# A change to a kernel

A Trainium2 kernel in Tile. Each change is traced through the code before it is run; then its result is given, and at the end why.

## The inputs

From the reference program:

~~~python
D_MODEL = 1024
BATCH = 1
SEQ = 256
DEPTH = 1
PLE_DIM = 256
D_CONF = D_MODEL // 2
D_SC = D_MODEL // 2
N_GROUPS_CONF = 8
N_GROUPS_SC = 8
CONF_KERNEL = 31
SC_KERNEL = 3
FFN_KERNEL = 3
D_FF = 2816
EPS = 1e-6
W_IN_COLS = 2 * D_CONF + 3 * D_SC + 2 * D_MODEL
HEAD_DIM = 64
SWA_Q_HEADS = 8
SWA_KV_HEADS = 2
SWA_GROUP = SWA_Q_HEADS // SWA_KV_HEADS
WINDOW = 128
DIFF_HEADS = 4
DIFF_V_DIM = 2 * HEAD_DIM
SWA_WIDTH = SWA_Q_HEADS * HEAD_DIM
DIFF_WIDTH = DIFF_HEADS * DIFF_V_DIM
MIX_WIDTH = SWA_WIDTH + DIFF_WIDTH
QA_COLS = SWA_Q_HEADS * HEAD_DIM
KA_COLS = SWA_KV_HEADS * HEAD_DIM
VA_COLS = SWA_KV_HEADS * HEAD_DIM
QB_COLS = DIFF_HEADS * 2 * HEAD_DIM
KB_COLS = DIFF_HEADS * 2 * HEAD_DIM
VB_COLS = DIFF_HEADS * DIFF_V_DIM
IN_COLS = QA_COLS + KA_COLS + VA_COLS + QB_COLS + KB_COLS + VB_COLS
Q_BLOCK = 128
D_FF_2 = 4 * D_MODEL
CONV_WIDTH = 3
_drawn_inputs = setup_inputs
def setup_inputs(seed=0):
    out = dict(first_inputs(seed))
    for name, value in second_inputs(seed + 1).items():
        if name != "x":
            out[name + "_2"] = value
    return out
def setup_inputs(seed=0):
    import zlib
    import numpy as np
    out = dict(_drawn_inputs(seed))
    spreads = {}
    factors = {'b_gate': 8.0,
     'ln_a_b': 4.768,
     'conv_f_b': 4.076,
     'g_ple': 5.335,
     'diff_lq1_2': 6.161,
     'diff_lk1_2': 5.218,
     'conv_b_2': 3.421,
     'diff_lq2_2': 64.0,
     'diff_lk2_2': 64.0}
    for name, (base, spread) in spreads.items():
        noise = np.random.default_rng([zlib.crc32(name.encode()), seed]).standard_normal(out[name].shape)
        drawn = base * np.exp(spread * noise) if base else spread * noise
        out[name] = __import__('jax').numpy.asarray(drawn.astype(out[name].dtype))
    for name, factor in factors.items():
        out[name] = (out[name] * factor).astype(out[name].dtype)
    return out
~~~

## The kernel

This version passes the check below. Parts that the changes do not touch are left out, as marked.

~~~python
import heapq
import math
from contextlib import ExitStack
import numpy as np
import concourse.bass as bass
import concourse.tile as tile
from concourse import mybir
from concourse._compat import with_exitstack
from concourse.masks import make_identity
F32 = mybir.dt.float32
F32R = mybir.dt.float32r
AF = mybir.ActivationFunctionType
ALU = mybir.AluOpType
AX = mybir.AxisListType
P = 128
T = 256
DM = 1024
EPS = 1e-6
NEG = -1.0e37
LAMBDA_INIT = 0.8 - 0.6 * math.exp(0.0)
GROUP = 8
def _alibi(n):
    def pow2(m):
        start = 2.0 ** (-8.0 / m)
        return [start ** (i + 1) for i in range(m)]
    if math.log2(n).is_integer():
        s = pow2(n)
    else:
        c = 2 ** int(math.floor(math.log2(n)))
        s = pow2(c) + pow2(2 * c)[0::2][: n - c]
    return [float(v) for v in np.array(sorted(s, reverse=True), dtype=np.float32)]
SLOPES = _alibi(12)
QA_PERM = [h * 64 + d for c in range(4) for h in (c, c + 4) for d in range(64)]
LAG1, LAG2 = 4, 6
def _blocks(name, ms, ks):
    return [(name, k, m) for k in ks for m in ms]
def _order():
    o = {}
    r8 = range(8)
    o["a"] = _blocks("w_in", (0, 4, 1, 5, 2, 6, 3, 7), r8)
    for c in range(0, 16, 2):
        o["gate", c] = _blocks("w_in", (20 + c,), r8) + _blocks("w_in", (21 + c,), r8)
    for c in range(4):
        o["sc", c] = (
            _blocks("w_in", (12 + c,), r8) + _blocks("w_in", (16 + c,), r8) + _blocks("w_in", (8 + c,), r8)
        )
    for n, nk in (("w_ple", 2), ("w_b_out", 4), ("w_a_out", 4), ("w_o", 8)):
        for j in range(0, 8, 2):
            o[n, j] = _blocks(n, (j,), range(nk)) + _blocks(n, (j + 1,), range(nk))
            if n in ("w_o", "w_b_out") and j == 2:
                o[n, 0] = _blocks(n, range(4), range(nk))
                del o[n, 2]
    def ffn(up, down, n, lag, first, whole):
        o[up, 0] = _blocks(up, [m for j in range(first) for m in (j, n + j)], r8)
        for j in range(first, n):
            o[up, j] = _blocks(up, (j,), r8) + _blocks(up, (n + j,), r8)
            if j >= lag:
                o[down, j - lag] = _blocks(down, r8, (j - lag,))
        for k in range(n - lag, n):
            o[down, k] = _blocks(down, r8, (k,))
    ffn("w_up", "w_down", 22, LAG1, 2, False)
    o["w_ple_gate", 0] = _blocks("w_ple_gate", range(4), r8)
    for j in (4, 6):
        o["w_ple_gate", j] = _blocks("w_ple_gate", (j,), r8) + _blocks("w_ple_gate", (j + 1,), r8)
    o["qa"] = _blocks("w_in_2", (0, 4, 1, 2), r8)
    o["qc"] = _blocks("w_in_2", (3,), r8)
    for k in r8:
        o["v", k] = _blocks("w_in_2", (5, 14, 15, 16, 17), (k,))
    for h in range(4):
        o["qk", h] = _blocks("w_in_2", (6 + h,), r8) + _blocks("w_in_2", (10 + h,), r8)
    for k in r8:
        o["w_out_2", k] = _blocks("w_out_2", r8, (k,))
    ffn("w_up_2", "w_down_2", 32, LAG2, 4, True)
    return o
ORDER = _order()
def _groups():
    groups, cur = [], []
    for key, blocks in ORDER.items():
        sizes = None
        if key in ("a", ("w_down_2", 0)) or key[0] == "v":
            assert not cur
        if key == "a":
            sizes = [2, 2, 4]
        if key[0] == "v":
            sizes = [5]
        for b in blocks:
            cur.append(b)
            if len(cur) == (sizes[0] if sizes else GROUP):
                groups.append(cur)
                cur = []
                if sizes:
                    sizes.pop(0)
    return groups
GROUPS = _groups()
NBLK = sum(len(g) for g in GROUPS)
VECS = [
    ("g_mix", 8), ("b_gate", 16), ("conv_a_w", 4 * 31), ("conv_a_b", 4), ("ln_a_g", 4),
    ("ln_a_b", 4), ("conv_b_w", 3 * 4), ("g_ffn", 8), ("conv_f_w", 3 * 22), ("conv_f_b", 22),
    ("g_ple", 8), ("g_final", 8), ("attn_pre_g_2", 8), ("swa_out_g_2", 4),
    ("diff_subln_g_2", 1), ("attn_post_g_2", 8), ("ffn_pre_g_2", 8), ("conv_w_2", 3 * 64),
    ("conv_b_2", 64), ("ffn_post_g_2", 8), ("swa_sinks_2", 8),
    ("diff_lq1_2", 64), ("diff_lk1_2", 64), ("diff_lq2_2", 64), ("diff_lk2_2", 64),
]
VOFF = {}
_o = 0
for _n, _w in VECS:
    VOFF[_n] = _o
    _o += _w
NV = _o
def _dist():
    q = np.arange(P)[:, None]
    k = np.arange(P)[None, :]
    diag = np.where(q >= k, q - k, -NEG).astype(np.float32)
    prev = (q + P - k).astype(np.float32)
    prev_w = np.where(q + P - k < 128, prev, -NEG).astype(np.float32)
    return np.ascontiguousarray(
        np.stack([np.concatenate([diag, prev_w, diag], 1), np.concatenate([diag, prev, diag], 1)], 1)
    )
ACT_SETS = (AF.Sigmoid, AF.Silu, AF.Gelu_apprx_tanh, AF.Exp)
class Plan:
    def __init__(self):
        self.clock = dict.fromkeys(("pe", "dve", "act", "pool", "dma"), 0.0)
        self.written, self.read = {}, {}
        self.now, self.heap, self.waiting, self.n, self.busy = 0.0, [], [], 0, False
        self.fill = {"dve": [], "act": []}
        self.table, self.by = None, {}
    def at(self, tiles):
        return max([self.written.get(t.tensor.name, 0.0) for t in tiles], default=0.0)
    def op(self, eng, cost, outs, ins):
        names = [t.tensor.name for t in outs]
        start = max(self.clock[eng], self.at(ins) + (0.08 if eng == "pe" else 0.0))
        for n in names:
            start = max(start, self.read.get(n, 0.0))
            if eng != "pe" and self.by.get(n) != eng:
                start = max(start, self.written.get(n, 0.0))
        end = start + cost
        self.clock[eng] = end
        lat = {"pe": 0.2, "dma": 1.9}.get(eng, 0.13)
        for n in names:
            self.written[n] = end + lat
            self.by[n] = eng
        for t in ins:
            self.read[t.tensor.name] = max(self.read.get(t.tensor.name, 0.0), end)
        if eng == "pe":
            self.now = max(self.now, end)
        return end
    def spawn(self, gen):
        try:
            y = next(gen)
        except StopIteration:
            return
        if callable(y):
            self.waiting.append((y, gen))
        elif isinstance(y, str):
            self.fill[y].append(gen)
        else:
            self.n += 1
            at = self.now + y if isinstance(y, (int, float)) else self.at(y) - 0.15
            heapq.heappush(self.heap, (at, self.n, gen))
    def _ready(self):
        moved = True
        while moved:
            moved = False
            for i, (c, g) in enumerate(self.waiting):
                if c():
                    del self.waiting[i]
                    self.spawn(g)
                    moved = True
                    break
    def _idle(self, limit):
        for e, gens in self.fill.items():
            if gens and self.clock[e] < limit:
                return e
        return None
    def work(self, until=0.0):
        if self.busy:
            return
        self.busy = True
        self._ready()
        while True:
            limit = max(self.now, until)
            if self.heap and self.heap[0][0] <= limit:
                at, _, g = heapq.heappop(self.heap)
                self.now = max(self.now, at)
                self.spawn(g)
            else:
                e = self._idle(limit + 0.1)
                if e is None:
                    break
                self.now = max(self.now, min(until, self.clock[e]))
                self.spawn(self.fill[e].pop(0))
            self._ready()
        self.busy = False
    def until(self, cond):
        self.busy = True
        self._ready()
        while not cond():
            e = self._idle(self.heap[0][0] if self.heap else math.inf)
            if e is None:
                at, _, g = heapq.heappop(self.heap)
                self.now = max(self.now, at)
                self.spawn(g)
            else:
                self.now = max(self.now, self.clock[e])
                self.spawn(self.fill[e].pop(0))
            self._ready()
        self.busy = False
class Engine:
    def __init__(self, plan, name, eng):
        self.plan, self.name, self.eng = plan, name, eng
    def __getattr__(self, op):
        f = getattr(self.eng, op)
        def call(*args, **kw):
            r = f(*args, **kw)
            out = kw["out"] if "out" in kw else args[0]
            outs = [out] + [kw[k] for k in ("accum_out",) if k in kw]
            rest = list(args[0 if "out" in kw else 1 :]) + [kw[k] for k in kw if k not in ("out", "accum_out")]
            ins = [a for a in rest if hasattr(a, "tensor")]
            self.plan.op(self.name, self.cost(op, out, ins, args, kw), outs, ins)
            return r
        return call
    def cost(self, op, out, ins, args, kw):
        n = math.prod(out.shape[1:])
        p = sum(1 for a in ins if math.prod(a.shape[1:]) == 1)
        if self.name == "pe":
            if op == "transpose":
                return 0.107
            if ins[0].tensor.dtype == F32R:
                return 0.0025 + n / 2400
            return 0.215 if n < 3 else n / 600
        if self.name == "act":
            c = (0.053 if ins[0].tensor.name[:2] == "ps" else 0.095) + 0.00083 * n + 0.095 * p + (0.1 if "accum_out" in kw else 0.0)
            func = args[2] if op == "activation" else None
            if func in ACT_SETS and func != self.plan.table:
                self.plan.table = func
                c += 1.28
            return c
        if self.name == "pool":
            if kw.get("op") == ALU.pow:
                return 0.07 + 0.28 * n
            return 0.14 + 0.00213 * n
        if self.name == "dma":
            return 0.1 + 128 * 4 * n / 360e3
        if op == "tensor_reduce":
            n = math.prod(ins[0].shape[1:])
        if op == "reciprocal":
            return 0.07 + 0.0063 * n
        if op == "tensor_scalar" and ins[0].tensor.name[:2] != "ps":
            return 0.11 + 0.00053 * n
        return 0.067 + 0.00105 * n + (0.06 if op == "scalar_tensor_tensor" and p else 0.0)
@with_exitstack
def block_kernel(ctx: ExitStack, tc: tile.TileContext, w, xT, pT, vec, dist, gpost, out):
    nc = tc.nc
    plan = Plan()
    V, S, G, TE, D = (
        Engine(plan, n, e)
        for n, e in (
            ("dve", nc.vector), ("act", nc.scalar), ("pool", nc.gpsimd), ("pe", nc.tensor), ("dma", nc.sync)
        )
    )
    cpool = ctx.enter_context(tc.tile_pool(name="cpool", bufs=1))
    wpool = ctx.enter_context(tc.tile_pool(name="wpool", bufs=3))
    ap = ctx.enter_context(tc.tile_pool(name="ap", bufs=1))
    ps = ctx.enter_context(tc.tile_pool(name="ps", bufs=8, space=bass.MemoryType.PSUM))
    ctx.enter_context(tc.manual_schedule())
    uid = [0]
    def nm(s):
        uid[0] += 1
        return f"{s}{uid[0]}"
    class Bank:
        def __init__(self):
            self.t = ps.tile([P, 512], F32, tag="ps", name=nm("ps"))
            self.open = False
        def __getitem__(self, k):
            return self.t[k]
        def half(self, i):
            return self.t[:, i * T : (i + 1) * T]
        def pair(self):
            return self.t.rearrange("p (a t) -> p a t", a=2)
        def first(self):
            r = not self.open
            self.open = True
            return r
    NC = 79
    def cf():
        return ap.tile([P, T], F32, tag="c", name=nm("cf"), bufs=NC)
    def cr():
        return ap.tile([P, T], F32R, tag="c", name=nm("cr"), bufs=NC)
    def pair():
        return ap.tile([P, 2, T], F32, tag="pair", name=nm("pair"), bufs=10)
    def small(n, tag="small", bufs=12):
        return ap.tile([P, n], F32, tag=tag, name=nm(tag), bufs=bufs)
    raw, split = {}, {}
    offs = [0]
    for g in GROUPS:
        offs.append(offs[-1] + len(g))
    nload, nsplit, pos = [0], [0], [0, 0]
    LEAD, HL = 4, 6
    pool_lo = [0]
    def ring(tag, i, bufs, dtype):
        t = wpool.tile([P, GROUP * P], dtype, tag=tag, name=f"{tag}{i}", bufs=bufs)
        names[tag, i] = t.tensor.name
        old = names.pop((tag, i - bufs), None)
        plan.read[t.tensor.name] = plan.read.get(old, 0.0)
        return t
    names = {}
    EARLY, LAST2 = 4, 4
    WARMA, WARMB = 8, 14
    POOL_LO, PL1, PL2, LIVE = 8, 0, 0, 4
    def load_to(g):
        while nload[0] <= min(g, len(GROUPS) - 1):
            i = nload[0]
            n = len(GROUPS[i])
            t = ring("raw", i, 4, F32)
            src = w[offs[i] * P * P : offs[i + 1] * P * P].rearrange("(p f) -> p f", p=P)
            D.dma_start(out=t[:, : n * P], in_=src)
            raw[i] = t
            nload[0] += 1
    def split_task(i):
        n = len(GROUPS[i]) * P
        t = raw.pop(i)
        yield [t]
        hi = ring("hi", i, HL, F32R)
        S.copy(hi[:, :n], t[:, :n])
        yield [hi]
        lo = ring("lo", i, HL, F32R)
        e = G if pool_lo[0] and i % 8 < pool_lo[0] else V
        e.tensor_tensor(lo[:, :n], t[:, :n], hi[:, :n].bitcast(F32), op=ALU.subtract)
        split[i] = (hi, lo)
        if i >= 4:
            load_to(i + 4)
    def split_to(g):
        while nsplit[0] <= min(g, len(GROUPS) - 1):
            load_to(nsplit[0])
            plan.spawn(split_task(nsplit[0]))
            nsplit[0] += 1
    def block(b, n=1):
        g, i = pos
        if i == 0:
            split_to(g + LEAD)
            if g not in split:
                plan.until(lambda: g in split)
        assert GROUPS[g][i] == b, (GROUPS[g][i], b)
        hi, lo = split[g]
        r = (hi[:, i * P : (i + n) * P], lo[:, i * P : (i + n) * P])
        i += n
        if i == len(GROUPS[g]):
            split.pop(g)
            g, i = g + 1, 0
        pos[0], pos[1] = g, i
        return r
    def mmul(o, lhsT, rhs, first, last, cost=None):
        TE.matmul(o, lhsT=lhsT, rhs=rhs, start=first, stop=last, skip_group_check=True)
    def run(key, dst, xs, lastk, hook=None):
        for n, b in enumerate(ORDER[key]):
            _, k, m = b
            if hook:
                hook(n, k)
            if xs[k] is None:
                plan.until(lambda: xs[k] is not None)
            wh, wl = block(b)
            xh, xl = xs[k]
            plan.work(plan.at((wh, wl, xh, xl)))
            bank, i = dst[m]
            o = bank.half(i)
            mmul(o, wh, xh, bank.first(), False)
            mmul(o, wh, xl, False, False)
            mmul(o, wl, xh, False, k == lastk)
    vt = cpool.tile([P, NV], F32, name="vt")
    gm = cpool.tile([P, 8], F32, name="gm")
    x = [cf() for _ in range(8)]
    D.dma_start(out=gm, in_=vec[:, VOFF["g_mix"] : VOFF["g_mix"] + 8])
    D.dma_start(out=x[0], in_=xT[0])
    load_to(2)
    D.dma_start(out=x[1], in_=xT[1])
    load_to(3)
    ident = cpool.tile([P, P], F32, name="ident")
    make_identity(nc, ident)
    ones = cpool.tile([P, P], F32, name="ones")
    G.memset(ones, 1.0)
    ones512 = cpool.tile([P, P], F32, name="ones512")
    G.memset(ones512, 1.0 / 512)
    means = {}
    for d in (1024, 512, 128):
        m = cpool.tile([P, 1], F32, name=f"mean{d}")
        G.memset(m, 1.0 / d)
        means[d] = m
    mh = cpool.tile([P, 8], F32, name="mh")
    G.memset(mh, -0.5)
    dt = cpool.tile([P, 2, 3 * P], F32, name="dt")
    def preload(func):
        S.activation(small(1, "pre", 1), mh[:, :1], func)
    pt = [None, None]
    def vec1(name, i):
        return vt[:, VOFF[name] + i : VOFF[name] + i + 1]
    def split_task2(src, store, i):
        hi, lo = cr(), cr()
        S.copy(hi, src)
        yield [hi]
        V.tensor_tensor(lo, src, hi.bitcast(F32), op=ALU.subtract)
        store[i] = hi, lo
    def lo_scaled(src, hi, scale, store, i, s=None):
        yield [hi]
        lo = cr()
        V.scalar_tensor_tensor(lo, src, scale, hi.bitcast(F32), op0=ALU.mult, op1=ALU.subtract)
        store[i] = hi, lo
        if s is not None:
            plan.spawn(s.later(src))
    class Sum:
        def __init__(self, n, eng=None):
            self.acc, self.left, self.eng = None, n, eng or G
        def add(self, t):
            if self.acc is None:
                self.acc = t
            else:
                n = cf()
                self.eng.tensor_tensor(n, self.acc, t, op=ALU.add)
                self.acc = n
            self.left -= 1
        def square(self, src, **kw):
            t = cf()
            S.activation(t, src, AF.Square, **kw)
            self.add(t)
        def later(self, src, **kw):
            yield "act"
            self.square(src, **kw)
        def done(self):
            return self.left == 0
        def mean(self, q, d, col=0):
            for h in range(2):
                TE.matmul(
                    q[:, col + h : col + h + 1], lhsT=self.acc[:, h * P : (h + 1) * P], rhs=means[d],
                    start=True, stop=True,
                )
    def rstd(src, n, add=None):
        v = small(n)
        V.tensor_scalar(v, src, EPS, None, op0=ALU.add)
        r = small(n)
        G.tensor_tensor(r, v, mh[:, :n], op=ALU.pow)
        return r
    def spread_mm(q, r2):
        for h in range(2):
            TE.matmul(
                q[:, h * P : (h + 1) * P], lhsT=r2[:, h : h + 1].to_broadcast([P, P]), rhs=ident,
                start=True, stop=True,
            )
    def norm_task(s, d, box, keep=True):
        yield s.done
        yield [s.acc]
        q = Bank()
        s.mean(q, d)
        yield [q.t]
        r = rstd(q[:, :2], 2)
        yield [r]
        spread_mm(q[:, T:], r)
        if keep:
            yield [q.t]
            o = cf()
            S.copy(o, q[:, T:])
            box[0] = o
        else:
            box[0] = q[:, T:]
    def bc2(r):
        return r.unsqueeze(1).to_broadcast([P, 2, T])
    def evac_pair(q, r):
        u = pair()
        V.tensor_tensor(u, q.pair(), bc2(r), op=ALU.mult)
        return u
    s1, r1 = Sum(8), [None]
    xs = [None] * 8
    def take_x(c):
        hi, lo = cr(), cr()
        S.activation(hi, x[c], AF.Identity, scale=gm[:, c : c + 1])
        yield [hi]
        V.scalar_tensor_tensor(lo, x[c], gm[:, c : c + 1], hi.bitcast(F32), op0=ALU.mult, op1=ALU.subtract)
        xs[c] = (hi, lo)
        yield "act"
        s1.square(x[c])
    plan.spawn(norm_task(s1, DM, r1))
    xn = [None] * 8
    def xn_task():
        yield lambda: r1[0] is not None
        yield [r1[0]]
        ts, hs = [], []
# ... lines 485 to 498 left out
    def warm(n):
        z = Bank()
        for _ in range(n):
            TE.transpose(z[:, :P], ident, ident)
# ... lines 503 to 514 left out
    def hook_a(n, k):
        if n % 8 in (2, 6):
            c = 2 * k + 2 + (n % 8 == 6)
            if c < 8:
                plan.spawn(take_x(c))
# ... lines 520 to 528 left out
    def pt_task():
        yield 40.0
        for c in range(2):
            plan.spawn(split_task2(pt[c], pt, c))
    plan.spawn(pt_task())
    acc = [None] * 4
    lastconv = [False]
    def conv_task():
        yield lambda: r1[0] is not None
# ... lines 538 to 558 left out
        for k in range(29, -1, -1):
            s = 30 - k
            for c in range(4):
# ... lines 562 to 564 left out
                )
                yield "dve"
        lastconv[0] = True
        pool_lo[0] = 0
# ... lines 569 to 571 left out
    def gate_task(c, q):
        yield [q.t]
        if c < 4:
            yield lambda: r1[0] is not None
            u = evac_pair(q, r1[0])
            yield [u]
        for i in range(2):
            g = cf()
            S.activation(g, u[:, i, :] if c < 4 else q.half(i), AF.Sigmoid, bias=vec1("b_gate", c + i))
            gates[c + i] = g
# ... lines 582 to 585 left out
    def conv3_first(src, wn, n, j, bn):
        t = cf()
        if bn is None:
            S.activation(t, src, AF.Identity, scale=vec1(wn, 2 * n + j))
        else:
            S.activation(t, src, AF.Identity, scale=vec1(wn, 2 * n + j), bias=vec1(bn, j))
        return t
    def conv3_rest(t, src, wn, n, j):
        for k in (1, 0):
            s = 2 - k
            V.scalar_tensor_tensor(
                t[:, s:], src[:, : T - s], vec1(wn, k * n + j), t[:, s:], op0=ALU.mult, op1=ALU.add
            )
# ... lines 599 to 617 left out
    def ln_task():
# ... lines 619 to 636 left out
        rl = [None]
        plan.spawn(norm_task(sv, 512, rl, False))
        yield lambda: rl[0] is not None
        yield [rl[0]]
# ... lines 641 to 647 left out
    def yb_task(j, q):
        yield [q.t]
        for i in range(2):
            t = cf()
            V.tensor_tensor(t, q.half(i), gates[8 + j + i], op=ALU.mult)
            yb[j + i] = t
# ... lines 654 to 659 left out
    def yp_task(j, q):
        yield [q.t]
        for i in range(2):
            t = cf()
            S.copy(t, q.half(i))
            yp[j + i] = t
# ... lines 666 to 679 left out
    def mix_task(j, q):
        yield [q.t]
        for i in range(2):
            t = cf()
            V.tensor_tensor(t, q.half(i), gates[j + i], op=ALU.mult)
            V.tensor_tensor(t, t, yb[j + i], op=ALU.add)
            plan.spawn(split_task2(t, mix, j + i))
# ... lines 687 to 692 left out
    def res_task(j, q, s, h, g):
        yield [q.t]
        for i in range(2):
            t = cf()
            V.tensor_tensor(t, q.half(i), x[j + i], op=ALU.add)
            x[j + i] = t
            hi = cr()
            S.activation(hi, t, AF.Identity, scale=vec1(g, j + i))
            plan.spawn(lo_scaled(t, hi, vec1(g, j + i), h, j + i, s))
# ... lines 702 to 711 left out
    def ffn_first(up, first, n, h, evac):
        qs = [Bank() for _ in range(first)]
        dst = {}
        for j in range(first):
            dst[j], dst[n + j] = (qs[j], 0), (qs[j], 1)
        run((up, 0), dst, h, 7)
        for j in range(first):
            plan.spawn(evac(j, qs[j]))
# ... lines 720 to 768 left out
    gsq = ap.tile([P, 8, 2], F32, tag="gsq", name="gsq", bufs=1)
# ... lines 770 to 825 left out
    r45 = small(2, "r45", 1)
    rx, rdone, vdone = [None], [False], [False]
    def r45_task():
        yield lambda: n45[0] == 8
# ... lines 830 to 851 left out
        for j in range(8):
            yield "dve"
            t = cf()
            V.scalar_tensor_tensor(t, x[j], vec1("g_final", j), rx[0], op0=ALU.mult, op1=ALU.mult)
# ... lines 856 to 858 left out
    def sc_tile(tag, bufs):
        return ap.tile([P, 3 * P], F32, tag=tag, name=nm(tag), bufs=bufs)
    live = [0]
# ... lines 862 to 892 left out
    def qk_evac(q, r, out_):
        yield lambda: rdone[0]
        yield [q.t, rqp]
        u = pair()
        V.tensor_tensor(u, q.pair(), r, op=ALU.mult)
        out_(u)
    def o1(u):
        qa[0], ka[0] = u[:, 0, :], u[:, 1, :]
    def o2(u):
        qa[1], qa[2] = u[:, 0, :], u[:, 1, :]
# ... lines 903 to 909 left out
    def qc_task(q):
        yield lambda: rdone[0]
        yield [q.t, rqp]
        t = cf()
        V.tensor_tensor(t, q.half(0), rqp[:, 0, :], op=ALU.mult)
        qa[3] = t
# ... lines 916 to 919 left out
    def swa_head(g, c):
        h = g * 4 + c
        yield lambda: qa[c] is not None
        box = []
        plan.spawn(softmax_task(qa[c], ka[0], g * 64, 0, SLOPES[h], h, box))
        yield lambda: len(box) > 0
        t, rs = box[0]
        pn = sc_tile("pn", 8)
        V.tensor_scalar(pn[:, :P], t[:, :P], rs[:, 0:1], None, op0=ALU.mult)
        V.tensor_scalar(pn[:, P:], t[:, P:], rs[:, 1:2], None, op0=ALU.mult)
        pw[g][c] = pn
        live[0] -= 1
    def swa_task():
        heads = [(g, c) for g in range(2) for c in range(4)]
        for g, c in heads:
            plan.spawn(swa_head(g, c))
            yield lambda: live[0] < LIVE
        yield lambda: vdone[0] and all(p is not None for r in pw for p in r)
        yo = [Bank(), Bank()]
        for g in range(2):
            pts = []
            for b in range(3):
# ... lines 942 to 945 left out
                t = ap.tile([P, 512], F32, tag="pT", name=nm("pT"), bufs=4)
# ... lines 947 to 957 left out
            yield [pts[1]]
            TE.matmul(o1, lhsT=va0, rhs=pts[1], start=True, stop=False)
            yield [pts[2]]
            TE.matmul(o1, lhsT=va1, rhs=pts[2], start=False, stop=True)
        red = cf()
        for b in range(2):
            yield [yo[b].t]
            sq = ap.tile([P, 512], F32, tag="pT", name=nm("pT"), bufs=4)
# ... lines 966 to 997 left out
    for k in range(8):
# ... lines 999 to 1002 left out
        for tt in range(2):
            plan.work()
            xh, xl = (z[:, tt * P : (tt + 1) * P] for z in h4[k])
            for i, (a, b) in enumerate(((0, 256), (256, 640))):
                o = vq[tt][i][:, : b - a]
                mmul(o, xh, wh[:, a:b], k == 0, False)
                mmul(o, xh, wl[:, a:b], False, False)
                mmul(o, xl, wh[:, a:b], False, k == 7)
    vv = []
    for tt in range(2):
        vv.append(cpool.tile([P, 640], F32, name=f"vv{tt}"))
# ... lines 1014 to 1037 left out
    def diff_task(h, q):
# ... lines 1039 to 1043 left out
        for m in range(2):
            plan.spawn(softmax_task(u[:, 0, :], u[:, 1, :], m * 64, 1, SLOPES[8 + h], None, maps))
            yield 1.0
        yield lambda: len(maps) == 2
        (t0, r0_), (t1, r1_) = maps
        V.tensor_scalar(r1_, r1_, nlam, None, op0=ALU.mult)
# ... lines 1050 to 1063 left out
        c0 = 128 + h * P
        TE.matmul(o[:, :T], lhsT=vv[0][:, c0 : c0 + P], rhs=pd[:, :T], start=True, stop=False)
        TE.matmul(o[:, P:T], lhsT=vv[1][:, c0 : c0 + P], rhs=pd[:, T:], start=False, stop=True)
        yield [o.t]
        y = cf()
# ... lines 1069 to 1110 left out
    for p in range(4):
        sq = ap.tile([P, 512], F32, tag="pT", name=nm("pT"), bufs=4)
# ... lines 1113 to 1132 left out
    def x5_task():
        for j in range(8):
            t = og[j // 2][:, j % 2, :]
            V.tensor_tensor(t, t, q6[:, T:], op=ALU.mult)
            n = cf()
            V.tensor_tensor(n, t, x[j], op=ALU.add)
            x[j] = n
            hi = cr()
            S.activation(hi, n, AF.Identity, scale=vec1("ffn_pre_g_2", j))
            plan.spawn(lo_scaled(n, hi, vec1("ffn_pre_g_2", j), h7, j, s7))
            yield "dve"
    def xt_task():
        for p in range(4):
# ... lines 1146 to 1187 left out
    def run_half(tt, k, wh, wl, fh, fl, banks=(0, 1)):
        plan.work(plan.at((wh, wl, fh, fl)))
        a, b = (z[:, tt * P : (tt + 1) * P] for z in (fh, fl))
        for i in banks:
            o = down[tt][i].t
            cs = slice(i * 512, (i + 1) * 512)
            mmul(o, a, wh[:, cs], k == 0, False)
            mmul(o, a, wl[:, cs], False, False)
            mmul(o, b, wh[:, cs], False, k == 31)
    def run_down(k):
        if f[k] is None:
            plan.until(lambda: f[k] is not None)
        ops = block(ORDER["w_down_2", k][0], 8) + f[k]
        f[k] = ()
        for tt in range(2):
            run_half(tt, k, *ops)
    ended = [0, 0, 0]
    def last_task(tt):
        sm = small(2)
        ogs = [pair().rearrange("p a t -> p (a t)") for i in range(2)]
        for i in range(2):
            yield lambda: ended[1 + tt] > i
            t = ap.tile([P, 512], F32, tag="pT", name=nm("pT"), bufs=4)
# ... lines 1211 to 1221 left out
        for i in range(2):
            t = ap.tile([P, 512], F32, tag="pT", name=nm("pT"), bufs=4)
            xi = xt[tt][i].rearrange("p a t -> p (a t)")
            n = 2 if tt and i else 1
            for c in range(n):
                cs = slice(c * 512 // n, (c + 1) * 512 // n)
# ... lines 1228 to 1258 left out
def _feat(a):
    a = np.asarray(a, np.float32).reshape(-1, P)
    return a.T
def _host(inputs):
    a = {k: np.asarray(v) for k, v in inputs.items()}
    mats = {k: a[k].reshape(a[k].shape[-2:]) for k in a if k.startswith("w_")}
    win2 = mats["w_in_2"]
    cols = QA_PERM + list(range(512, 2304))
# ... lines 1267 to 1270 left out
    for g in GROUPS:
        n = len(g)
        v = w[o : o + n * P * P].reshape(P, n, P)
        for i, (name, k, j) in enumerate(g):
# ... lines 1275 to 1289 left out
def kernel(**inputs):
    import concourse.bacc as bacc
    from concourse.bass_utils import run_bass_kernel_spmd
    arrays = _host(inputs)
    nc = bacc.Bacc("TRN2", target_bir_lowering=False, num_devices=1)
    args = [
        nc.dram_tensor(f"{k}_in", list(v.shape), mybir.dt.from_np(v.dtype), kind="ExternalInput").ap()
        for k, v in arrays.items()
    ]
    out = nc.dram_tensor("out_0", [T, DM], F32, kind="ExternalOutput").ap()
    with tile.TileContext(nc) as tc:
        block_kernel(tc, *args, out)
    r = run_bass_kernel_spmd(nc, [{f"{k}_in": v for k, v in arrays.items()}], core_ids=[0])
    got = r.results[0]["out_0"]
    return np.ascontiguousarray(got).reshape(1, T, DM)
~~~

## The check

Each version is built for the chip and then run in the instruction-level simulator with its race detector on. The run must end, and the outputs must be finite and agree with the reference within bounds. A version can fail by a data race, a semaphore race, a deadlock, NaN or inf, wrong values, a read of memory that it has not written, or a refusal by the build. The simulator fills memory that was never written with NaN and refuses most reads of bytes that still belong to an earlier tile. Tile gives a tile its slot at its first write; tiles of one tag take their slots in the order in which the code first writes them, while other ready work may be reordered; a deadlock over slots is found when the kernel is built.

## Change 1, to the kernel above

~~~diff
--- before.py
+++ after.py
@@ -281,7 +281,7 @@
             r = not self.open
             self.open = True
             return r
-    NC = 79
+    NC = 50
     def cf():
         return ap.tile([P, T], F32, tag="c", name=nm("cf"), bufs=NC)
     def cr():
~~~

### Trace

1. The diff has one hunk: `NC = 79` becomes `NC = 50`. It touches pool `ap`, tag `"c"`, through `bufs=NC` in `cf()` and `cr()`. Every such tile is [128, 256] of 4 bytes, so shapes, indices, PSUM banks and the other tags keep their values.

2. Space: a slot takes 256 * 4 = 1024 bytes per partition. The tag goes from 79 KiB to 50 KiB, so the build has 29 KiB more room. No refusal for space can come from this; closed in one line.

3. Does a smaller count let a tile overwrite live data? Tile gives a slot only after every accessor of the old tile has released it, and it generates those waits itself. Tag reuse therefore costs waiting, not corruption. No race or stale read follows from the number. The remaining question is whether more than 50 tiles must be held at once.

4. How much can order bend? The code enters `tc.manual_schedule()`, and `Plan` decides the order in which instructions are written. `Plan.op` follows clocks and tile times, and nothing in it counts the slots of tag `"c"`. No generator yields on `NC`. So a 51st first write is emitted whether or not a slot can be free by then.

5. Count at the start. `x = [cf() for _ in range(8)]` holds 8, and `res_task` reads `x[j + i]` only after `w_o`, so these 8 last through the whole first mixer. `take_x` makes `hi, lo = cr(), cr()` for 8 values of c: 16 more, 24 in all. `square` and `Sum.add` add short-lived tiles, and `r1` holds one. This stage fits in 50.

6. Middle of the first mixer. `gate_task` uses `evac_pair(q, r1[0])` for c < 4 but plain `q.half(i)` for c >= 4, so from gate 4 the moving operand must already be normalised. `xn = [None] * 8` is the store for it. `run` unpacks `xh, xl = xs[k]`, so each entry is a hi/lo pair: 16 tiles, if made by `cr()`. The body of `xn_task` is partly left out, so the `cr()` call itself is not seen.

7. Count while the `sc` blocks run. `x` is 8. The normalised pairs are 16, read up to the last `sc` block since `("sc", 3)` covers all eight k. `gates` is 16: each is a `cf()` written after its bank; `gates[8..15]` are read in `yb_task` after `w_b_out`, and `gates[0..7]` in `mix_task`, later still. That makes 40.

8. What else overlaps? `acc = [None] * 4` is the depthwise convolution, and its loop `for k in range(29, -1, -1)` with four channels gives 120 vector steps yielding `"dve"`. A step over about 256 columns costs near 0.39 by `cost`, about 47 us, while each lo split of 1024 columns takes another 1.14 us of the same engine. One m of eight blocks takes 24 matmuls of 0.109, about 2.6 us. The 16 gate columns last about 42 us and the 12 `sc` columns about 31 us. So the convolution runs well into `sc`, with 4 accumulators and 4 sources: 48. Whether all of these come from `cf()` is in lines left out of `conv_task`.

9. `pt_task` yields 40.0 and then `split_task2` makes two pairs by `cr()`: 4 tiles kept for `w_ple`, which follows `sc` in `_order`. The count is 52. The `sc` outputs feed `w_b_out` as hi/lo pairs, so by c = 3 up to 6 more wait: about 58, before temporaries such as `conv3_first`'s `cf()`.

10. Could that be hidden by early release? The gates, `x` and the `pt` pairs have their readers after `sc` in issue order, and the operand pairs are needed by the matmuls still to come. A new `"c"` write on ScalarE or VectorE would wait for a release behind it. `tc.manual_schedule()` keeps each engine's instructions in the written order, so later readers on ScalarE and VectorE sit behind the stalled write, and the matmuls later wait on tiles those engines produce. The cycle closes.

11. Later places, briefly: near the end of `w_a_out`, `x` 8, `yb` 8, `yp` 8, `gates[0..7]` 8, the input pairs 8 and a growing `mix` of up to 16 also come near 50, less those freed along the way. This is a second, less certain excess.

12. Weighing: the printed holders alone reach 8 + 16 + 4 plus normalised pairs and convolution tiles, whose allocation is partly unseen but whose need is visible. Races, NaN and space close by steps 2 and 3. The forecast is a slot deadlock on tag `"c"`, found when the kernel is built; the residue of doubt is that hidden lines might reuse tiles in place.

Verdict before the run: it deadlocks (chance of passing: 6 in 100).

### Result

The version deadlocked.

~~~text
DeadlockException: Deadlock detected!
Tile cr120_1323 (needed by I-1329, InstTensorTensor from kernel.py::214) is waiting for a slot of tag 'c' of pool 'ap' (bufs=50); all of that tag's slots are held by cf100_921, cf102_998, cf103_1000, cf105_1079, cf106_1081, cf113_1165, cf114_1167, cf118_1288, cf1_71, cf2_72, cf3_73, cf4_74, cf5_75, cf6_76, cf7_77, cf80_593, cf81_595, cf82_597, cf83_599, cf88_674, cf89_676, cf8_78, cf90_689, cf91_691, cf93_758, cf94_760, cf96_837, cf97_839, cf99_919, cr107_1131, cr108_1132, cr109_1134, cr110_1135, cr119_1322, cr50_424, cr52_436, cr53_438, cr55_448, cr56_450, cr58_460, cr59_462, cr61_474, cr62_4 [cut]
Tile raw41_1440 (needed by I-1441, InstDMACopy from kernel.py::214) is waiting for a slot of tag 'raw' of pool 'wpool' (bufs=4); all of that tag's slots are held by raw37_1283, raw38_1320, raw39_1360, raw40_1401.
If the tiles on a line above must be live at the same time, raise bufs= for their tag or give some of them another tag.
  line 1300, in kernel: with tile.TileContext(nc) as tc:
~~~

## Why change 1 failed

Another version passed the same check. Against the failing version (the hunks that bear on the fault; 4 others are left out):

~~~diff
--- before.py
+++ after.py
@@ -281,7 +291,7 @@
             r = not self.open
             self.open = True
             return r
-    NC = 50
+    NC = 79
     def cf():
         return ap.tile([P, T], F32, tag="c", name=nm("cf"), bufs=NC)
     def cr():
~~~

`NC = 50` leaves tag `c` fewer slots than the printed issue order holds at once. At the stop 50 tiles hold slots. 43 names are shown, with the last cut off; seven more are missing. The names shown are `x` (`cf1` to `cf8`) 8, other `cf` 21, `cr107` to `cr110` and `cr119` 5, and nine of the group from `cr50`.

`cr119_1322` and `cr120_1323` are adjacent, which fits a `hi, lo = cr(), cr()` pair. `hi` took the last slot and `lo`, the `InstTensorTensor`, found none.

The likely make-up is `x` 8, normalised pairs 16, `gates` 16, accumulators 4, `pt` pairs 4, `cf118` and `cr119`, which is 50. The gates and `x` are freed only by readers issued later (`yb_task`, `mix_task`, `res_task`), and these lie behind work needing `cr120`. `tc.manual_schedule()` keeps VectorE's instructions in the written order, so any `lo` split queued there behind the stalled write would not run either. That may be why `raw41_1440` waits as well, but which engine those splits used is not shown, since the line that sets `pool_lo[0]` above 0 is left out.

The rule, from the message: tiles of one tag that are live together need that many `bufs`, or some of them another tag. `NC = 79` cures it. The other hunks are not printed, but they are not needed: the kernel above, with 79 and without them, passed.

On a chip. The build stops while the instructions are being ordered, so no program exists and nothing reaches a chip.

The trace in hindsight. Steps 7 to 10 decided it: 40, then convolution and `pt` tiles, then a write that waits for a release by readers issued behind it. The cause is the real one.

Step 8, "4 accumulators and 4 sources: 48", was a guess on left-out lines. The names fit 4 accumulators and leave no room for 4 sources. Step 9's "52" and "about 58" inherit it; the stop came at 50, likely on the first output pair of `sc`.

Step 8, "each lo split of 1024 columns takes another 1.14 us of the same engine", is unsupported: with `pool_lo[0]` at `POOL_LO`, which is 8, the line picks `G` for every `i`, and the line that would set it is left out. The conclusion that the convolution "runs well into `sc`" loses that support; its own 47 us stand against 42 us of gate columns.

Step 11, "near 50": its list sums to 8 * 5 + 16 = 56 before releases. That second excess was not run at 50; with 79 slots the passing version clears it.

To carry over. When `bufs` of a shared tag is cut under a fixed issue order, add up the tiles whose last readers come later in that order, and compare the sum with the new count at the busiest stage.
